# Two-layer modulated trunk: grouped-query attention, convolution module, squared-ReLU MLPs

A Trainium2 kernel in Tile, and a series of changes to it. Each change is traced through the code, then its result is given.

Layer 0 normalises and modulates the tokens, runs 16-head attention over 256 context and 512 token keys, and applies an MLP; layer 1 replaces attention by a gated 31-tap depthwise convolution with LayerNorm and Silu. The residual lives in eight feature-major tiles x[j] of 128 by 512, with tokens stored as four phases of 128 so that the convolution becomes shifted Toeplitz matmuls plus a few end taps added on VectorE. Weights stream through wraw, are split into F32R high and low parts, mostly in whl, and each product with these parts is three TensorE matmuls accumulated in PSUM, mostly in banks that rotate over the tags "mm" (3 slots) and "pv" (2 slots). ScalarE evaluates the transcendentals from table sets preloaded in program order, and VectorE and GpSimd do the elementwise work. The framework derives the semaphores from the tile accesses, and in the attention loop a manual schedule covers TensorE, ScalarE and VectorE.

## The inputs

The reference program's inputs, by name, type and shape:

~~~text
x: float32 [1, 512, 1024]
c: float32 [1, 1024]
ctx: float32 [1, 256, 1024]
c_ctx: float32 [1024]
norm1_g: float32 [2, 1024]
norm2_g: float32 [2, 1024]
mod_w: float32 [2, 1024, 6144]
mod_b: float32 [2, 6144]
mlp_up: float32 [2, 1024, 4096]
mlp_down: float32 [2, 4096, 1024]
gqa_w_qkv: float32 [1, 1024, 1536]
gqa_q_g: float32 [1, 64]
gqa_k_g: float32 [1, 64]
gqa_w_o: float32 [1, 1024, 1024]
conv_w_pw1: float32 [1, 1024, 2048]
conv_b_pw1: float32 [1, 2048]
conv_w_dw: float32 [1, 31, 1024]
conv_b_dw: float32 [1, 1024]
conv_ln_g: float32 [1, 1024]
conv_ln_b: float32 [1, 1024]
conv_w_pw2: float32 [1, 1024, 1024]
conv_b_pw2: float32 [1, 1024]
diff_w_qkv: float32 [0, 1024, 3072]
diff_q_g: float32 [0, 64]
diff_k_g: float32 [0, 64]
diff_lam_q1: float32 [0, 64]
diff_lam_k1: float32 [0, 64]
diff_lam_q2: float32 [0, 64]
diff_lam_k2: float32 [0, 64]
diff_subln_g: float32 [0, 128]
diff_w_o: float32 [0, 1024, 1024]
swa_w_qkv: float32 [0, 1024, 1536]
swa_q_g: float32 [0, 64]
swa_k_g: float32 [0, 64]
swa_sink: float32 [0, 16]
swa_w_o: float32 [0, 1024, 1024]
~~~

## The kernel

This version passes the check below. Parts that the changes do not touch are left out, as marked.

~~~python
from contextlib import ExitStack
import numpy as np
import concourse.bass as bass
import concourse.tile as tile
from concourse import mybir
from concourse._compat import with_exitstack
F32 = mybir.dt.float32
F32R = mybir.dt.float32r
AF = mybir.ActivationFunctionType
ALU = mybir.AluOpType
AX = mybir.AxisListType
PSUM = bass.MemoryType.PSUM
P = 128
D = 1024
NT = D // P
SEQ = 512
CTX = 256
DFF = 4096
HD = 64
NH = 16
NKV = 4
NKEY = CTX + SEQ
NKT = NKEY // P
TAPS = 31
PAD = TAPS // 2
EPS = 1e-6
NPH = 4
NGRP = D * NPH // P
NBLK = 7
SHUF = 2
OFFJ = 6
LASTD = 3
KVCUT = [2, 3, 4]
NU = 16
SPLIT = (3,)
POOLW = (11, 12, 13, 43, 44, 56)
WOT = ((4, 4, 0), (0, 0, 0))
FULL = [t for t in range(NKT) if t not in SPLIT]
B0 = 1
SHORT = (0, 1, 2, 4)
def taps_of(blocks):
    return [(NPH * sh + d + PAD, d, sh) for sh in range(-4, 5) for d in range(1 - NPH, NPH)
            if sh + 4 in blocks and 0 <= NPH * sh + d + PAD < TAPS]
ENDS = taps_of([0, 8])
ALL_ENDS = ENDS + taps_of([B0])
PAR = [("cc", 16), ("b01", 16), ("modb", 96), ("n1g", 16), ("n2g", 16), ("bpw1", 16), ("bdw", 8), ("lng", 8), ("lnb", 8), ("bpw2", 8), ("wend", NT * len(ALL_ENDS))]
POFF = {}
_o = 0
for _n, _w in PAR:
    POFF[_n] = (_o, _w)
    _o += _w
NPAR = _o
HS = [slice(0, 256), slice(256, 512)]
CST = [("ident", P), ("sel", 2), ("cos", 4 * 32), ("sin", 4 * 32), ("qg", HD), ("kg", HD), ("i32", 32)]
COFF = {}
# ... lines 56 to 59 left out
NCST = _o
@with_exitstack
def trunk(ctx: ExitStack, tc: tile.TileContext, par, cst, xT, cT, modp, modt, wqkv, wo, up, down, pw1, wtoe, pw2, out):
    nc = tc.nc
    pers = ctx.enter_context(tc.tile_pool(name="pers", bufs=1))
    wraw = ctx.enter_context(tc.tile_pool(name="wraw", bufs=2))
    whl = ctx.enter_context(tc.tile_pool(name="whl", bufs=4))
    sm = ctx.enter_context(tc.tile_pool(name="sm", bufs=4))
    tp = ctx.enter_context(tc.tile_pool(name="tp", bufs=1))
    def tmp(n=512, dt=F32):
        return tp.tile([P, n], dt, tag="t", name="t", bufs=6)
    ps = ctx.enter_context(tc.tile_pool(name="ps", bufs=1, space=PSUM))
    rr = [0]
    def mm_bank():
        i = rr[0] % 5
        rr[0] += 1
        if i < 3:
            return ps.tile([P, 512], F32, tag="mm", name="mm", bufs=3)
        return ps.tile([P, 512], F32, tag="pv", name="pv", bufs=2)
    def sn_bank():
        return ps.tile([P, 512], F32, tag="sn", name="sn", bufs=2)
    def ms_bank():
        return ps.tile([P, 512], F32, tag="ms", name="ms", bufs=1)
    par_t = pers.tile([P, NPAR], F32, name="par_t")
    nc.sync.dma_start(par_t, par)
    def pcol(name, i=0, n=1):
        o, _ = POFF[name]
        return par_t[:, o + i:o + i + n]
    cst_t = pers.tile([P, NCST], F32, name="cst_t")
    ident = cst_t[:, 0:P]
    sel = cst_t[0:4, P:P + 2]
    ones = pers.tile([P, P], F32, name="ones")
    nc.vector.memset(ones, 1.0)
    inv_d = pers.tile([P, P], F32, name="inv_d")
    nc.vector.memset(inv_d, 1.0 / D)
    ones_r = pers.tile([P, P], F32R, name="ones_r")
    nc.scalar.copy(ones_r, ones)
    def act_set(name):
        tc.keep_in_program_order(nc.scalar.preload_act_table_set(name))
    act_set("natural_log_exp_and_others")
    sil = pers.tile([P, NT, 2], F32, name="sil")
    sil4 = pers.tile([P, NT * 4 + 96], F32R, name="sil4")
# ... lines 102 to 111 left out
    spare = [pers.tile([P, SEQ], F32, tag=f"{n}{j}", name="m2") for j in range(4, NT) for n in ("hh", "hl")]
    extra = [None, 0]
    def split_parts(raw, pos):
# ... lines 115 to 118 left out
        def part(i, eng=nc.gpsimd if pos in POOLW else nc.vector):
            hi = pool.tile([P, 1024], F32R, tag="whi", name="whi", bufs=4)
            lo = pool.tile([P, 1024], F32R, tag="wlo", name="wlo", bufs=4)
            r = raw[:, i * 1024:(i + 1) * 1024]
            nc.scalar.copy(hi, r)
            eng.tensor_tensor(out=lo, in0=r, in1=hi.bitcast(F32), op=ALU.subtract)
            res.append((hi, lo))
        def at(o, n):
            hi, lo = res[o // 1024]
            o %= 1024
            return hi[:, o:o + n], lo[:, o:o + n]
        return lambda *e: part(0, *e), lambda *e: part(1, *e), at
    def split(raw, pos):
        first, second, at = split_parts(raw, pos)
        first()
        second()
        return at
# ... lines 136 to 141 left out
    def mlp_order():
        seq = [("u", 0), ("u", 1)]
        for g in range(8):
            seq.append(("d", g))
            if g + 2 < 8:
                seq.append(("u", g + 2))
        return seq
    mlp_end = []
    def mlp_w(l):
        for kind, g in mlp_order():
            for i in range(2):
                wlist.append(up[l, 2 * g + i] if kind == "u" else down[l, g, i])
        mlp_end.append(len(wlist))
# ... lines 155 to 162 left out
    def w_load():
        raw = wraw.tile([P, 2048], F32, tag="raw", name="raw")
        nc.sync.dma_start(raw, wlist[wpos[0]])
        wpos[0] += 1
        return raw, wpos[0] - 1
    def w_fetch():
        if wpos[0] < len(wlist):
            wready.append(split(*w_load()))
    def w_next(ahead=1):
        while len(wready) < 1 + ahead and wpos[0] < len(wlist):
            w_fetch()
        return wready.pop(0)
    def w_prefetch(n):
        while len(wready) < n and wpos[0] < len(wlist):
            w_fetch()
    def rsqrt_small(v, n):
        s = sm.tile([P, 8], F32, tag="s1", name="s1")
        nc.scalar.activation(s[:, :n], v, AF.Ln)
        r0 = sm.tile([P, 8], F32, tag="s2", name="s2")
        nc.scalar.activation(r0[:, :n], s[:, :n], AF.Exp, scale=-0.5)
        t = sm.tile([P, 8], F32, tag="s3", name="s3")
        nc.vector.tensor_tensor(out=t[:, :n], in0=r0[:, :n], in1=r0[:, :n], op=ALU.mult)
        nc.vector.scalar_tensor_tensor(out=t[:, :n], in0=t[:, :n], scalar=-0.5, in1=v, op0=ALU.mult, op1=ALU.mult)
        r = sm.tile([P, 8], F32, tag="s4", name="s4")
        nc.vector.scalar_tensor_tensor(out=r[:, :n], in0=t[:, :n], scalar=1.5, in1=r0[:, :n], op0=ALU.add, op1=ALU.mult)
        return r
    def rstd_bcast(sqs, st, rb):
# ... lines 190 to 195 left out
        v = sm.tile([P, 8], F32, tag="s0", name="s0")
# ... lines 197 to 204 left out
    class SqAcc:
        def __init__(self, eng):
            self.t = [None, None]
            self.eng = eng
        def add(self, src, hf):
            s = tmp(256)
            nc.scalar.activation(s, src, AF.Square)
            if self.t[hf] is None:
                self.t[hf] = pers.tile([P, 256], F32, tag="sqa", name="sqa", bufs=4)
                self.eng.tensor_copy(self.t[hf], s)
            else:
                self.eng.tensor_tensor(out=self.t[hf], in0=self.t[hf], in1=s, op=ALU.add)
    def norm_half(sq, hf, A, B):
        if hf == 0:
            norm_half.sn = [sn_bank(), sn_bank()]
        rb = norm_half.sn[hf][:, 0:256]
        rstd_bcast([sq.t[hf]], norm_half.sn[hf][:, 256:258], rb)
        for j in range(NT):
            modulate(x[j][:, HS[hf]], rb, A(j), B(j), hh[j][:, HS[hf]], hl[j][:, HS[hf]], 256)
    def pair_gemm(evac, after, ticks=(0, 0, 0)):
        mod_run(ticks[0])
        ws = [w_next(1), w_next(1)]
        accs = [mm_bank() for _ in range(4)]
        for hf in range(2):
            hs = HS[hf]
            for k in range(NT):
                for i in range(4):
                    passes(accs[i][:, hs], *ws[i // 2](k * 256 + i % 2 * P, P), hh[k][:, hs], hl[k][:, hs],
                           k == 0, k == NT - 1)
            if evac is not None:
                for i in range(4):
                    evac(i, hf, accs[i][:, hs])
            mod_run(ticks[1 + hf])
            if after is not None:
                after(hf)
        return accs
    def modulate(src, rb, A, B, hi, lo, n):
        t = tmp()
        nc.vector.scalar_tensor_tensor(out=t[:, :n], in0=src, scalar=A, in1=rb[:, :n], op0=ALU.mult, op1=ALU.mult)
        nc.scalar.activation(hi, t[:, :n], AF.Identity, bias=B)
        nc.vector.scalar_tensor_tensor(out=lo, in0=t[:, :n], scalar=B, in1=hi.bitcast(F32), op0=ALU.add, op1=ALU.subtract)
    def passes(acc, ahi, alo, bhi, blo, first, last):
        nc.tensor.matmul(acc, lhsT=ahi, rhs=bhi, start=first, stop=False)
        nc.tensor.matmul(acc, lhsT=ahi, rhs=blo, start=False, stop=False)
        nc.tensor.matmul(acc, lhsT=alo, rhs=bhi, start=False, stop=last)
    mcol = pers.tile([P, 12, NT], F32, name="mcol")
    gcol = pers.tile([P, 12, NT], F32, name="gcol")
    modi = {}
    sbc = pers.tile([P, D], F32, name="sbc")
    def mod_slot(l, v):
        return l * 6 + v
    mod_raw = []
    def mod_fetch():
        if len(mod_raw) + mod_pos[0] < len(mod_units):
            idx, b, i = mod_units[mod_pos[0] + len(mod_raw)]
            raw = wraw.tile([P, 1024], F32, tag="mraw", name="mraw", bufs=2)
            nc.sync.dma_start(raw, modt[idx, b, :, i * 1024:(i + 1) * 1024])
            mod_raw.append(raw)
    def mod_unit(raw, idx, b, i, pool):
# ... lines 264 to 274 left out
        part = sm.tile([P, 4], F32, tag="mp", name="mp")
# ... lines 276 to 283 left out
    def mod_final(l, v):
        s = mod_slot(l, v)
        mb = pcol("modb", l * 48 + v * 8, 8)
        nc.vector.tensor_tensor(out=mcol[:, s], in0=mcol[:, s], in1=mb, op=ALU.add)
        if v in (1, 4):
            g = pcol("n1g" if v == 1 else "n2g", l * 8, 8)
            nc.vector.scalar_tensor_tensor(out=gcol[:, s], in0=mcol[:, s], scalar=1.0, in1=g, op0=ALU.add, op1=ALU.mult)
    MODV = [(0, 2), (0, 3), (0, 4), (0, 5)] + [(1, v) for v in range(6)]
    mod_units = [(i, b, h) for i in range(10) for b in range(4) for h in range(2)]
    mod_pos = [0]
    def mod_run(k, pool=None):
        for _ in range(k):
            if mod_pos[0] < len(mod_units):
                while len(mod_raw) < 2 and len(mod_raw) + mod_pos[0] < len(mod_units):
                    mod_fetch()
                u = mod_units[mod_pos[0]]
                mod_pos[0] += 1
                mod_unit(mod_raw.pop(0), *u, pool)
                mod_fetch()
    def col(l, v, j):
        return mcol[:, mod_slot(l, v), j:j + 1]
    def acol(l, v, j):
        return gcol[:, mod_slot(l, v), j:j + 1]
    def relu2(mp, at, key, acc):
        r = tmp()
        nc.scalar.activation(r, acc, AF.Relu)
        ah = mp.tile([P, SEQ], F32R, tag="ah", name="ah", bufs=10)
        al = mp.tile([P, SEQ], F32R, tag="al", name="al", bufs=10)
        nc.scalar.activation(ah, r, AF.Square)
        a = tmp()
        nc.vector.tensor_tensor(out=a, in0=acc, in1=r, op=ALU.mult)
        nc.vector.tensor_tensor(out=al, in0=a, in1=ah.bitcast(F32), op=ALU.subtract)
        at[key] = (ah, al)
    def mlp(l, after):
        final = after is None
        sq = SqAcc(nc.vector)
        with tc.tile_pool(name=f"mlp{l}", bufs=1) as mp:
            at = {}
            extra[0], extra[1] = mp, mlp_end[l]
            for kind, g in mlp_order():
                if kind == "u" and g == 0:
                    accs = pair_gemm(None, None)
                    for i in range(4):
                        relu2(mp, at, i, accs[i])
                        mod_run(1)
                elif kind == "u":
                    for i in range(2):
                        w = w_next()
                        accs = [mm_bank() for _ in range(2)]
                        for k in range(NT):
                            for m in range(2):
                                passes(accs[m], *w(k * 256 + m * P, P), hh[k], hl[k], k == 0, k == NT - 1)
                        for m in range(2):
                            relu2(mp, at, g * 4 + i * 2 + m, accs[m])
                            mod_run(1)
                elif g < 7 or final:
                    for i in range(2):
                        w = w_next()
                        for m in range(4):
                            if m % 2 and l == 0:
                                mod_run(1)
                            j = i * 4 + m
                            parts = [slice(0, SEQ)]
                            if g == 7 and j == NT - 1:
                                parts = HS
                            for hs in parts:
                                acc = mm_bank()
                                for k in range(4):
                                    ah, al = at[g * 4 + k]
                                    passes(acc[:, hs], *w(k * 512 + m * P, P), ah[:, hs], al[:, hs], k == 0, k == 3)
                                nc.vector.scalar_tensor_tensor(out=x[j][:, hs], in0=acc[:, hs], scalar=col(l, 5, j),
                                                               in1=x[j][:, hs], op0=ALU.mult, op1=ALU.add)
                                if g == 7:
                                    nc.sync.dma_start(out[:, j, hs], x[j][:, hs])
                else:
                    ws = [w_next(1), w_next(1)]
                    w_prefetch(2)
                    for hf in range(2):
                        hs = HS[hf]
                        for j in range(NT):
                            acc = mm_bank()
                            for k in range(4):
                                ah, al = at[g * 4 + k]
                                passes(acc[:, hs], *ws[j // 4](k * 512 + j % 4 * P, P), ah[:, hs], al[:, hs], k == 0, k == 3)
                            nc.vector.scalar_tensor_tensor(out=x[j][:, hs], in0=acc[:, hs], scalar=col(l, 5, j),
                                                           in1=x[j][:, hs], op0=ALU.mult, op1=ALU.add)
                            sq.add(x[j][:, hs], hf)
                        after(sq, hf)
            extra[0] = None
    with ExitStack() as st0:
        ap = st0.enter_context(tc.tile_pool(name="ap", bufs=1))
        def mod_load(b, v, dst):
            res = []
            o = 0
            for t in dst:
                n = t.shape[1]
                nc.sync.dma_start(t, modp[b * 2 + v][:, o:o + n])
                res += [t[:, q:q + 512] for q in range(0, n, 512)]
                o += n
            return res
        def q4_pair():
            return [ap.tile([P, 1024], F32, tag="q4", name="mraw0", bufs=4) for _ in range(2)]
        mvq = {}
        def mod_prep(b, v, qs):
            for q in qs:
                raw = mraw0[b][v][q]
                hi = ap.tile([P, 512], F32R, tag="u", name="mhi", bufs=NU)
                lo = ap.tile([P, 512], F32R, tag="u", name="mlo", bufs=NU)
                nc.scalar.copy(hi, raw)
                eng = nc.vector if q % 2 or (b, v, q) == (0, 1, 2) else nc.gpsimd
                last = eng.tensor_tensor(out=lo, in0=raw, in1=hi.bitcast(F32), op=ALU.subtract)
                if eng is nc.gpsimd:
                    mvq["pool"] = last
                mvq[b, v, q] = hi, lo
        def mod_mv(b, v, qs):
            pr = mrow(b, v)[0:96]
            for q in qs:
                for e in range(2):
                    k = 2 * q + e
                    for i, w in enumerate(mvq[b, v, q]):
                        nc.tensor.matmul(pr, lhsT=sil4[:, 4 * k:4 * k + 96], rhs=w[:, e * 256:(e + 1) * 256],
                                         start=k == 0 and i == 0, stop=k == NT - 1 and i == 1)
        ab = pers.tile([P, 4, 2, 2, 2], F32, name="ab")
# ... lines 407 to 409 left out
        n1h = pers.tile([P, 8], F32, name="n1h")
        nc.vector.tensor_scalar(out=n1h, in0=pcol("n1g", 0, 8), scalar1=-0.5, scalar2=None, op0=ALU.mult)
        eps_t = pers.tile([P, 1], F32, name="eps_t")
        nc.vector.memset(eps_t, EPS)
        def mrow(b, v):
            if v == 0 and b % 2:
                return col_bank[:, 256:512]
            return row_bank[:, v * 256:(v + 1) * 256]
# ... lines 418 to 435 left out
            def fine():
                nc.vector.tensor_tensor(out=t, in0=r, in1=r, op=ALU.mult)
                yield
                nc.vector.scalar_tensor_tensor(out=t, in0=acc, scalar=EPS, in1=t, op0=ALU.add, op1=ALU.mult)
                yield
                nc.vector.scalar_tensor_tensor(out=r, in0=t, scalar=-3.0, in1=r, op0=ALU.add, op1=ALU.mult)
                yield
            return fine()
        cx, cx2 = [], []
        for i in range(4):
            t = ap.tile([P, 2 * CTX], F32, tag="u", name="cx", bufs=NU)
# ... lines 447 to 450 left out
        for j in range(NT):
            t = ap.tile([P, SEQ], F32, tag="kk", name="x0", bufs=8)
            nc.sync.dma_start(t, xT[:, j])
            x0.append(t)
        raw0 = wraw.tile([P, 2048], F32, tag="raw", name="raw")
# ... lines 456 to 460 left out
        early = [whl.tile([P, 1024], F32, tag=tag, name="m1", bufs=4) for tag in ("whi", "wlo")]
        mraw0.append([mod_load(1, 0, [wraw.tile([P, 1024], F32, tag="mraw", name="mraw", bufs=2) for _ in range(2)]),
# ... lines 463 to 466 left out
        rbc_s = ap.tile([P, CTX], F32, name="rbc_s")
        rbx_s = ap.tile([P, SEQ], F32, tag="vt", name="rbx_s")
# ... lines 469 to 471 left out
        def mod_t(b):
            del work[:], ts_[:]
            for j in (2 * b, 2 * b + 1):
                hh.append(pers.tile([P, SEQ], F32R, tag=f"hh{j}", name=f"hh{j}"))
                hl.append(pers.tile([P, SEQ], F32R, tag=f"hl{j}", name=f"hl{j}"))
                h = ap.tile([P, 2, CTX], F32R, tag="u", name="hc", bufs=NU)
# ... lines 478 to 484 left out
        def mod_hl():
            for t, (src, rb, n, hi, lo, A, B) in zip(ts_, work):
                nc.scalar.activation(hi, t[:, :n], AF.Identity, bias=B)
            for t, (src, rb, n, hi, lo, A, B) in zip(ts_, work):
                nc.vector.scalar_tensor_tensor(out=lo, in0=t[:, :n], scalar=B, in1=hi.bitcast(F32),
                                               op0=ALU.add, op1=ALU.subtract)
# ... lines 491 to 502 left out
        ET = mybir.EngineType
# ... lines 504 to 580 left out
        tq = ap.tile([P, 4, 2, HD], F32, name="tq")
        tk = ap.tile([P, 4, 2, HD], F32, name="tk")
# ... lines 583 to 594 left out
        def vview(t):
            return t.rearrange("p t (a b d) -> p t a b d", a=2, b=3)
        vt = ap.tile([P, len(FULL), 6 * HD], F32, tag="vt", name="vt")
        nc.gpsimd.memset(vview(vt)[:, :, :, 1, :], 1.0)
        if SPLIT:
            vh = ap.tile([P, len(SPLIT), 6 * HD], F32R, name="vh")
            vl = ap.tile([P, len(SPLIT), 6 * HD], F32R, name="vl")
# ... lines 602 to 604 left out
        for t in range(NKT // 2):
            kt2 = ap.tile([P, 2, NKV, HD], F32, tag="u", name="knat", bufs=NU)
            knat += [kt2[:, 0], kt2[:, 1]]
        qnat = [ap.tile([P, NH * HD], F32, tag="q4", name="qnat", bufs=4).rearrange("p (h d) -> p h d", d=HD) for t in range(4)]
        k1 = [ap.tile([P, NKEY], F32R, tag="kk", name=f"k1_{i}", bufs=8) for i in range(NKV)]
        k2 = [ap.tile([P, NKEY], F32R, tag="kk", name=f"k2_{i}", bufs=8) for i in range(NKV)]
        def head_rstd(acc, nh):
            s = tmp()
            nc.scalar.activation(s[:, :nh * HD], acc[:, :nh * HD], AF.Square)
            ss = sm.tile([P, 8], F32, tag="s0", name="s0")
            nc.vector.tensor_reduce(out=ss[:, :nh], in_=s[:, :nh * HD].rearrange("p (h d) -> p h d", d=HD),
                                    op=ALU.add, axis=AX.X)
            nc.vector.tensor_scalar(out=ss[:, :nh], in0=ss[:, :nh], scalar1=1.0 / HD, scalar2=EPS,
                                    op0=ALU.mult, op1=ALU.add)
            return rsqrt_small(ss[:, :nh], nh)
        def rope(acc, nh, tab, dst):
            n = nh * HD
            raw = tmp()
# ... lines 623 to 631 left out
            nc.vector.tensor_tensor(out=dst[:, :, 32:64], in0=m[1][:, :, 0:32], in1=m[0][:, :, 32:64], op=ALU.add)
        def scale_heads(dst, r, nh):
            return nc.gpsimd.tensor_tensor(out=dst, in0=dst, in1=r[:, :nh].unsqueeze(2).to_broadcast([P, nh, HD]), op=ALU.mult)
        def qkv_gemm(acc, hi_of, lo_of, ws):
            for half in range(2):
                for kk in range(4):
                    k = half * 4 + kk
                    w1, w2 = ws[half](kk * 512, 512)
                    nc.tensor.matmul(acc, lhsT=hi_of(k), rhs=w1, start=k == 0, stop=False)
                    nc.tensor.matmul(acc, lhsT=hi_of(k), rhs=w2, start=False, stop=False)
                    nc.tensor.matmul(acc, lhsT=lo_of(k), rhs=w1, start=False, stop=k == NT - 1)
# ... lines 643 to 681 left out
        def q_prep(pr):
            tps = ms_bank()
            for tt in range(4):
                nc.tensor.transpose(out=tps[:, tt * P:(tt + 1) * P],
                                    in_=qnat[tt][:, 2 * pr:2 * pr + 2, :].rearrange("p h d -> p (h d)"),
                                    identity=ident)
            qt[pr] = ap.tile([P, SEQ], F32, tag="u", name="qt", bufs=NU)
            nc.scalar.copy(qt[pr], tps)
        def q_copy(pr, e):
            q1 = ap.tile([P, SEQ], F32R, tag="u", name="q1", bufs=NU)
            q2 = ap.tile([P, SEQ], F32R, tag="u", name="q2", bufs=NU)
            src = qt[pr][e * HD:(e + 1) * HD]
            nc.vector.tensor_copy(q2[0:HD], src)
            nc.scalar.copy(q1[0:HD], src)
            nc.vector.tensor_tensor(out=q1[HD:2 * HD], in0=src, in1=q2[0:HD].bitcast(F32), op=ALU.subtract)
            qs[2 * pr + e] = (q1, q2)
        def row_max(h, tt):
            q1, _ = qs[h]
            kv = h // 4
            if tt == 0:
                nmx[h] = sm.tile([P, 4, 2], F32, tag="nm", name="nm")
            for b in range(2):
                sn = sn_bank()
                nc.tensor.matmul(sn[:, :384], lhsT=q1[:, tt * P:(tt + 1) * P], rhs=k1[kv][:, b * 384:(b + 1) * 384],
                                 start=True, stop=True)
                nc.vector.tensor_reduce(out=nmx[h][:, tt, b:b + 1], in_=sn[:, :384], op=ALU.max, axis=AX.X)
        def max_diag(h):
            nm = sm.tile([P, 4], F32, tag="nn", name="nn")
            nc.vector.tensor_reduce(out=nm, in_=nmx.pop(h), op=ALU.max, axis=AX.X, negate=True)
            dg = tmp(512, F32R)
            nc.vector.tensor_tensor(
                out=dg.rearrange("p (t q) -> p t q", t=4), in0=ident.unsqueeze(1).to_broadcast([P, 4, P]),
                in1=nm.unsqueeze(2).to_broadcast([P, 4, P]), op=ALU.mult)
            return dg
        def max_row(h, dg):
            mb = ms_bank()
            nc.tensor.matmul(mb, lhsT=ones_r, rhs=dg, start=True, stop=True)
            nc.scalar.copy(qs[h][1][HD:HD + 1], mb[HD:HD + 1])
# ... lines 720 to 738 left out
        def scores(h, t):
            q1, q2 = qs[h]
            kv = h // 4
            s = ps.tile([P, 512], F32, tag="mm", name="mm", bufs=3)
            nc.tensor.matmul(s, lhsT=k1[kv][:, t * P:(t + 1) * P], rhs=q1, start=True, stop=False)
            nc.tensor.matmul(s, lhsT=k2[kv][0:HD + 1, t * P:(t + 1) * P], rhs=q2[0:HD + 1], start=False, stop=True)
            p_ = ap.tile([P, SEQ], F32, tag="u", name="pp", bufs=NU)
# ... lines 746 to 748 left out
            hl_ = whl.tile([P, 1024], F32R, tag="whi" if SPLIT.index(t) % 2 else "wlo", name="phl")
            nc.scalar.activation(hl_[:, 0:512], s, AF.Exp, scale=1.0 / 8.0)
            return p_, hl_
        def split_p(p_, hl_):
            if hl_ is not None:
                nc.vector.tensor_tensor(out=hl_[:, 512:1024], in0=p_, in1=hl_[:, 0:512].bitcast(F32), op=ALU.subtract)
        def weigh(h, t, pv, p_, hl_):
            kv = h // 4
            i = (kv // 2 * 3 + kv % 2) * HD
            if hl_ is None:
                f = FULL.index(t)
                nc.tensor.matmul(pv, lhsT=vt[:, f, i:i + P], rhs=p_, start=t == 0, stop=t == NKT - 1)
            else:
                f = SPLIT.index(t)
                passes(pv, vh[:, f, i:i + P], vl[:, f, i:i + P], hl_[:, 0:512], hl_[:, 512:1024], t == 0, t == NKT - 1)
        opair = {}
        tasks = {}
        def later(g, fn):
            tasks.setdefault(g, []).append(fn)
        def finish(g, h, pv):
            qs.pop(h)
            e = h % 2
            if e == 0:
                opair[0] = [ap.tile([P, SEQ], F32, tag="u", name=n, bufs=NU) for n in ("dn", "ou")]
# ... lines 773 to 777 left out
            if e == 1:
                j = h // 2
                rd = ap.tile([P, SEQ], F32, tag="u", name="rd", bufs=NU)
                def recip():
                    nc.scalar.activation(rd, dn, AF.Ln)
                    nc.scalar.activation(rd, rd, AF.Exp, scale=-1.0)
                def newton():
                    nc.vector.tensor_tensor(out=dn, in0=dn, in1=rd, op=ALU.mult)
                    nc.vector.scalar_tensor_tensor(out=rd, in0=dn, scalar=-2.0, in1=rd, op0=ALU.add, op1=ALU.mult)
                def scale():
                    nc.vector.scalar_tensor_tensor(out=ou, in0=ou, scalar=-1.0, in1=rd, op0=ALU.mult, op1=ALU.mult)
                def hi():
                    nc.scalar.copy(hh[j], ou)
                def lo():
                    fin[0] = nc.vector.tensor_tensor(out=hl[j], in0=ou, in1=hh[j].bitcast(F32), op=ALU.subtract)
                last = h == NH - 1
# ... lines 794 to 799 left out
        with tc.manual_schedule(engines={mybir.EngineType.PE, mybir.EngineType.Activation, mybir.EngineType.DVE}):
            for g in range(NH * NKT + 3):
                h, t = divmod(g, NKT)
                if h < NH:
                    if t == 0:
                        pvs[h] = ps.tile([P, 512], F32, tag="pv", name="pv", bufs=2)
# ... lines 806 to 838 left out
    def proj_residual(l, v, after):
        sq = SqAcc(nc.vector)
        for half in range(2):
            def evac(i, hf, acc):
                j = half * 4 + i
                hs = HS[hf]
                nc.vector.scalar_tensor_tensor(out=x[j][:, hs], in0=acc, scalar=col(l, v, j), in1=x[j][:, hs],
                                               op0=ALU.mult, op1=ALU.add)
                sq.add(x[j][:, hs], hf)
            pair_gemm(evac, (lambda hf: after(sq, hf)) if half else None, WOT[half] if l == 0 else (0, 0, 0))
    def norm_mlp(l):
        return lambda sq, hf: norm_half(sq, hf, lambda j: acol(l, 4, j), lambda j: col(l, 3, j))
    def norm_conv(sq, hf):
        norm_half(sq, hf, lambda j: acol(1, 1, j), lambda j: col(1, 0, j))
    xp = ctx.enter_context(tc.tile_pool(name="xp", bufs=1))
    x = [xp.tile([P, SEQ], F32, name=f"x{j}") for j in range(NT)]
    for j in range(NT):
        nc.sync.dma_start(x[j], xT[:, j])
    proj_residual(0, 2, norm_mlp(0))
    mlp(0, norm_conv)
    mod_run(80)
    with ExitStack() as st1:
        cp = st1.enter_context(tc.tile_pool(name="cp", bufs=1))
        act_set("sigmoid_and_others")
        gb = sm.tile([P, 8], F32, tag="gb", name="gb", bufs=1)
        nc.vector.tensor_tensor(out=gb, in0=mcol[:, mod_slot(1, 2)], in1=pcol("bpw2", 0, 8), op=ALU.mult)
        wt = cp.tile([P, NGRP, NBLK * NPH], F32, name="wt")
        nc.sync.dma_start(wt, wtoe)
        z = []
        us, ugs = [], []
        zsum = cp.tile([P, SEQ], F32, name="zsum")
        cb = cp.tile([P, SEQ], F32, name="cb")
        qs = cp.tile([P, SEQ], F32, name="qs")
        ds_ = cp.tile([P, SEQ], F32, name="ds_")
        inv_h = cp.tile([P, P], F32, name="inv_h")
        nc.gpsimd.memset(inv_h, 2.0 / D)
        i32 = cst_t[:, COFF["i32"][0]:COFF["i32"][0] + 32]
        def end_taps(j, dst):
            src = ugs[j].rearrange("p (s i) -> p s i", s=NPH)
            dst = dst.rearrange("p (s i) -> p s i", s=NPH)
            for n, (k, d, sh) in enumerate(ALL_ENDS if j in SHORT else ENDS):
                so = slice(max(0, -d), NPH - max(0, d))
                si = slice(so.start + d, so.stop + d)
                io = slice(max(0, -sh), P - max(0, sh))
                ii = slice(io.start + sh, io.stop + sh)
                nc.vector.scalar_tensor_tensor(out=dst[:, so, io], in0=src[:, si, ii], scalar=pcol("wend", j * len(ALL_ENDS) + n),
                                               in1=dst[:, so, io], op0=ALU.mult, op1=ALU.add)
        def conv(j):
            u = us[j]
            cv = ps.tile([P, 512], F32, tag="pv", name="pv", bufs=2)
            last = j == NT - 1
            cvs = [cv] * NPH
            if last:
                cvs[LASTD:] = [mm_bank()] * (NPH - LASTD)
            zj = cp.tile([P, SEQ], F32, name=f"z{j}")
            off = None
            if j >= OFFJ:
                off = cp.tile([P, SEQ], F32, tag="off", name="off", bufs=2)
                nc.vector.tensor_scalar(out=off, in0=cb, scalar1=-1.0, scalar2=None, op0=ALU.mult)
                end_taps(j, off)
            for gq in range(4):
                tz = cp.tile([P, NBLK, P], F32, tag="tz", name="tz", bufs=5)
                b0 = 1 if j in SHORT else 0
                nc.vector.tensor_tensor(
                    out=tz[:, b0:].rearrange("p b (s c) -> p (b s) c", s=NPH),
                    in0=i32.unsqueeze(1).to_broadcast([P, (NBLK - b0) * NPH, 32]),
                    in1=wt[:, j * 4 + gq, b0 * NPH:].unsqueeze(2).to_broadcast([P, (NBLK - b0) * NPH, 32]), op=ALU.mult)
                for b in range(b0, NBLK):
                    nc.tensor.matmul(cvs[gq][:, gq * P:(gq + 1) * P], lhsT=tz[:, b], rhs=u[:, gq, b + B0:b + B0 + P],
                                     start=b == b0, stop=b == NBLK - 1)
            z.append(zj)
            for s in range(NPH):
                for gq in range(4):
                    ch = slice(gq * 32, (gq + 1) * 32)
                    dst, src = zj[ch, s * P:(s + 1) * P], cvs[gq][s * 32:(s + 1) * 32, gq * P:(gq + 1) * P]
                    if last and gq < LASTD:
                        nc.vector.scalar_tensor_tensor(out=dst, in0=src, scalar=pcol("bdw", j)[ch],
                                                       in1=off[ch, s * P:(s + 1) * P], op0=ALU.add, op1=ALU.add)
                    else:
                        nc.scalar.activation(dst, src, AF.Identity, bias=pcol("bdw", j)[ch])
                if last and s % 2:
                    center(j, s // 2, off)
            if off is None:
                end_taps(j, zj)
            if j < 4:
                if j == 0:
                    nc.gpsimd.tensor_copy(zsum, zj)
                else:
                    nc.gpsimd.tensor_tensor(out=zsum, in0=zsum, in1=zj, op=ALU.add)
                if j == 3:
                    m = ms_bank()
                    nc.tensor.matmul(m, lhsT=inv_h, rhs=zsum, start=True, stop=True)
                    nc.scalar.copy(cb, m)
                    for i in range(8):
                        center(i // 2, i % 2)
            elif not last:
                for hf in range(2):
                    center(j, hf, off)
        def center(j, hf, off=None):
            hs = HS[hf]
            if off is None:
                nc.vector.tensor_tensor(out=z[j][:, hs], in0=z[j][:, hs], in1=cb[:, hs], op=ALU.subtract)
            else:
                ch = slice(LASTD * 32 if j == NT - 1 else 0, P)
                nc.vector.tensor_tensor(out=z[j][ch, hs], in0=z[j][ch, hs], in1=off[ch, hs], op=ALU.add)
            s = tmp(256)
            nc.scalar.activation(s, z[j][:, hs], AF.Square)
            if j == 0:
                nc.vector.tensor_copy(qs[:, hs], s)
                nc.vector.tensor_copy(ds_[:, hs], z[j][:, hs])
            else:
                nc.vector.tensor_tensor(out=ds_[:, hs], in0=ds_[:, hs], in1=z[j][:, hs], op=ALU.add)
                nc.vector.tensor_tensor(out=qs[:, hs], in0=qs[:, hs], in1=s, op=ALU.add)
        for j in range(NT):
            if j == 0:
                accs4 = pair_gemm(None, None)
            if j < 2:
                accs = accs4[2 * j:2 * j + 2]
            else:
                w = w_next()
                accs = [mm_bank() for _ in range(2)]
                for k in range(NT):
                    for m in range(2):
                        passes(accs[m], *w(k * 256 + m * P, P), hh[k], hl[k], k == 0, k == NT - 1)
            sg = tmp()
            nc.scalar.activation(sg, accs[1], AF.Sigmoid, bias=pcol("bpw1", 8 + j))
            u = cp.tile([P, 4, P + 8], F32, tag="u", name="u", bufs=3)
            nc.gpsimd.memset(u[:, :, 0:4], 0.0)
            nc.gpsimd.memset(u[:, :, P + 4:], 0.0)
            ug = cp.tile([P, SEQ], F32, tag="ug", name="ug", bufs=3)
            nc.vector.scalar_tensor_tensor(out=ug, in0=accs[0], scalar=pcol("bpw1", j), in1=sg, op0=ALU.add, op1=ALU.mult)
            ugs.append(ug)
            for gq in range(4):
                for s in range(NPH):
                    dst, src = u[s * 32:(s + 1) * 32, gq, 4:P + 4], ug[gq * 32:(gq + 1) * 32, s * P:(s + 1) * P]
                    if gq < SHUF:
                        nc.scalar.copy(dst, src)
                    else:
                        nc.gpsimd.tensor_copy(dst, src)
            us.append(u)
            nc.scalar.activation(x[j], x[j], AF.Identity, bias=gb[:, j:j + 1])
            if j:
                conv(j - 1)
        act_set("natural_log_exp_and_others")
        conv(NT - 1)
        md, eq = sn_bank(), sn_bank()
        rs = [None, None]
        for hf in range(2):
            hs = HS[hf]
            nc.tensor.matmul(md[:, hs], lhsT=inv_d, rhs=ds_[:, hs], start=True, stop=True)
            nc.tensor.matmul(eq[:, hs], lhsT=inv_d, rhs=qs[:, hs], start=True, stop=True)
            m2 = tmp(256)
            nc.scalar.activation(m2, md[:, hs], AF.Square)
            var = cp.tile([P, 256], F32, name=f"var{hf}")
            nc.vector.scalar_tensor_tensor(out=var, in0=eq[:, hs], scalar=EPS, in1=m2, op0=ALU.add, op1=ALU.subtract)
            r0 = cp.tile([P, 256], F32, name=f"r0_{hf}")
            nc.scalar.activation(r0, var, AF.Ln)
# ... lines 996 to 998 left out
        for hf in range(2):
            hs = HS[hf]
            var, r0 = rs[hf]
            t = tmp(256)
            nc.vector.tensor_tensor(out=t, in0=r0, in1=r0, op=ALU.mult)
            nc.vector.tensor_tensor(out=t, in0=t, in1=var, op=ALU.mult)
            nc.vector.scalar_tensor_tensor(out=r0, in0=t, scalar=-3.0, in1=r0, op0=ALU.add, op1=ALU.mult)
            for j in range(NT):
                n = z[j][:, hs]
                nc.vector.tensor_tensor(out=n, in0=n, in1=md[:, hs], op=ALU.subtract)
                nc.vector.scalar_tensor_tensor(out=n, in0=n, scalar=-0.5, in1=r0, op0=ALU.mult, op1=ALU.mult)
                v = tmp(256)
                nc.scalar.activation(v, n, AF.Silu, bias=pcol("lnb", j), scale=pcol("lng", j))
                nc.scalar.copy(hh[j][:, hs], v)
                nc.gpsimd.tensor_tensor(out=hl[j][:, hs], in0=v, in1=hh[j][:, hs].bitcast(F32), op=ALU.subtract)
        act_set("natural_log_exp_and_others")
        proj_residual(1, 2, norm_mlp(1))
    mlp(1, None)
def _layout(inp):
    f = np.float32
    a = {k: np.asarray(v) for k, v in inp.items()}
    def cols(v):
        return np.ascontiguousarray(v.reshape(-1, P).T)
    par = np.zeros((P, NPAR), f)
    def put(name, v):
        o, w = POFF[name]
        par[:, o:o + w] = v
    cc = np.stack([a["c"].reshape(NT, P), a["c_ctx"].reshape(NT, P)], axis=2)
    put("cc", cc.transpose(1, 0, 2).reshape(P, 16))
    b01 = a["mod_b"][0][:2 * D].reshape(2, 4, 2, P)[::-1]
    put("b01", b01.transpose(3, 1, 0, 2).reshape(P, 16))
    put("modb", cols(a["mod_b"]))
    put("n1g", cols(a["norm1_g"]))
    put("n2g", cols(a["norm2_g"]))
    put("bpw1", cols(a["conv_b_pw1"]))
    put("bdw", cols(a["conv_b_dw"]))
    put("lng", cols(a["conv_ln_g"]))
    put("lnb", cols(a["conv_ln_b"]))
    put("bpw2", cols(a["conv_b_pw2"]))
    perm = np.concatenate([np.arange(0, HD, 2), np.arange(1, HD, 2)])
    cst = np.zeros((P, NCST), f)
    cst[:, :P] = np.eye(P, dtype=f)
    cst[:4, P:P + 2] = np.tile(np.eye(2, dtype=f), (2, 1))
    rows = SEQ // 64
    row = np.repeat(np.arange(rows, dtype=f), 64)
    col = np.tile(np.arange(64, dtype=f), rows)
    inv = (f(1.0) / np.power(f(10000.0), np.arange(0, 32, 2, dtype=f) / f(32))).astype(f)
    ang = np.concatenate([row[:, None] * inv, col[:, None] * inv], axis=-1).astype(f)
    for n, t in (("cos", np.cos(ang)), ("sin", np.sin(ang))):
        o, w = COFF[n]
        cst[:, o:o + w] = t.astype(f).reshape(P, 128)
    for n, k in (("qg", "gqa_q_g"), ("kg", "gqa_k_g")):
        o, w = COFF[n]
        cst[:, o:o + w] = a[k][0][perm][None, :]
    def fm(v):
        return np.ascontiguousarray(v.T.reshape(NT, P, -1).transpose(1, 0, 2))
    def ktile(w, n):
        kt = w.shape[0] // P
        return w.reshape(kt, P, -1, n).transpose(2, 1, 0, 3).reshape(-1, P, kt * n)
    mw = a["mod_w"]
    sh = ktile(mw[0][:, 0:D], 256)
    sc = ktile(mw[0][:, D:2 * D], 256)
    modp = np.ascontiguousarray(np.stack([sc, sh], axis=1).reshape(8, P, 2048))
    mv = [(0, 2), (0, 3), (0, 4), (0, 5)] + [(1, v) for v in range(6)]
    modt = np.stack([mw[l][:, v * D:(v + 1) * D].T.reshape(4, 2, P, D).transpose(0, 2, 1, 3).reshape(4, P, 2048)
                     for l, v in mv])
    hperm = np.concatenate([h * HD + perm for h in range(NH + NKV)] + [np.arange((NH + NKV) * HD, (NH + 2 * NKV) * HD)])
    wq = a["gqa_w_qkv"][0][:, hperm]
    wqkv = wq.reshape(2, 4, P, 3, 512).transpose(3, 0, 2, 1, 4).reshape(3, 2, P, 2048)
    upw = np.stack([ktile(a["mlp_up"][l], 256) for l in range(2)])
    dn = a["mlp_down"].reshape(2, 8, 4, P, 2, 512).transpose(0, 1, 4, 3, 2, 5).reshape(2, 8, 2, P, 2048)
    w1 = a["conv_w_pw1"][0].reshape(NT, P, 2, NT, P).transpose(3, 1, 0, 2, 4).reshape(NT, P, 2048)
    cst[:, COFF["i32"][0]:] = np.tile(np.eye(32, dtype=f), (NPH, 1))
    wd = a["conv_w_dw"][0]
    wt = np.zeros((NPH, 32, NGRP, NBLK, NPH), f)
    for si in range(NPH):
        for b in range(NBLK):
            for so in range(NPH):
                k = NPH * (b + B0 - 4) + si - so + PAD
                if 0 <= k < TAPS:
                    wt[si, :, :, b, so] = wd[k].reshape(NGRP, 32).T
    wt = wt.reshape(P, NGRP, NBLK * NPH)
    put("wend", wd[[k for k, _, _ in ALL_ENDS]].reshape(len(ALL_ENDS), NT, P).transpose(2, 1, 0).reshape(P, -1))
    res = {
        "par": par, "cst": cst,
        "xT": fm(a["x"][0].reshape(P, NPH, D).transpose(1, 0, 2).reshape(SEQ, D)), "cT": fm(a["ctx"][0]).reshape(P, NT * CTX),
        "modp": modp, "modt": modt, "wqkv": wqkv, "wo": ktile(a["gqa_w_o"][0], 256),
        "up": upw, "down": dn, "pw1": w1, "wtoe": wt, "pw2": ktile(a["conv_w_pw2"][0], 256),
    }
    return {k: np.ascontiguousarray(v) for k, v in res.items()}
_ORDER = ["par", "cst", "xT", "cT", "modp", "modt", "wqkv", "wo", "up", "down", "pw1", "wtoe", "pw2"]
def kernel(**inputs):
# ... lines 1091 to 1095 left out
    for name in _ORDER:
        v = lay[name]
        arrays[f"in_{name}_dram"] = v
        args.append(nc.dram_tensor(f"in_{name}_dram", v.shape, mybir.dt.from_np(v.dtype), kind="ExternalInput").ap())
    args.append(nc.dram_tensor("out_0_dram", (P, NT, SEQ), F32, kind="ExternalOutput").ap())
# ... lines 1101 to 1103 left out
    o = r.results[0]["out_0_dram"]
    return np.ascontiguousarray(o.reshape(P, NT, NPH, P).transpose(3, 2, 1, 0)).reshape(1, SEQ, D)
~~~

## The check

Each version is built for the chip and then run in the instruction-level simulator with its race detector on. The run must end, and the outputs must be finite and agree with the reference within bounds. A version can fail by a data race (a PSUM bank conflict among them), a semaphore race, a deadlock, NaN or inf, wrong values, a read of memory that it has not written, or a refusal by the build. The simulator fills memory that was never written with NaN and refuses most reads of bytes that still belong to an earlier tile. Tile gives a tile its slot at its first write; tiles of one tag take their slots in the order in which the code first writes them, while other ready work may be reordered; a deadlock over slots is found when the kernel is built.

## Change 1, to the kernel above

~~~diff
--- before.py
+++ after.py
@@ -32,18 +32,11 @@
 LASTD = 3
 KVCUT = [2, 3, 4]
 NU = 16
-SPLIT = (3,)
+SPLIT = (1, 4)
 POOLW = (11, 12, 13, 43, 44, 56)
 WOT = ((4, 4, 0), (0, 0, 0))
 FULL = [t for t in range(NKT) if t not in SPLIT]
-B0 = 1
-SHORT = (0, 1, 2, 4)
-def taps_of(blocks):
-    return [(NPH * sh + d + PAD, d, sh) for sh in range(-4, 5) for d in range(1 - NPH, NPH)
-            if sh + 4 in blocks and 0 <= NPH * sh + d + PAD < TAPS]
-ENDS = taps_of([0, 8])
-ALL_ENDS = ENDS + taps_of([B0])
-PAR = [("cc", 16), ("b01", 16), ("modb", 96), ("n1g", 16), ("n2g", 16), ("bpw1", 16), ("bdw", 8), ("lng", 8), ("lnb", 8), ("bpw2", 8), ("wend", NT * len(ALL_ENDS))]
+PAR = [("cc", 16), ("b01", 16), ("modb", 96), ("n1g", 16), ("n2g", 16), ("bpw1", 16), ("bdw", 8), ("lng", 8), ("lnb", 8), ("bpw2", 8), ("wend", 48)]
 POFF = {}
 _o = 0
 for _n, _w in PAR:
@@ -876,13 +869,14 @@
         def end_taps(j, dst):
             src = ugs[j].rearrange("p (s i) -> p s i", s=NPH)
             dst = dst.rearrange("p (s i) -> p s i", s=NPH)
-            for n, (k, d, sh) in enumerate(ALL_ENDS if j in SHORT else ENDS):
-                so = slice(max(0, -d), NPH - max(0, d))
-                si = slice(so.start + d, so.stop + d)
-                io = slice(max(0, -sh), P - max(0, sh))
-                ii = slice(io.start + sh, io.stop + sh)
-                nc.vector.scalar_tensor_tensor(out=dst[:, so, io], in0=src[:, si, ii], scalar=pcol("wend", j * len(ALL_ENDS) + n),
-                                               in1=dst[:, so, io], op0=ALU.mult, op1=ALU.add)
+            for n in range(6):
+                d = n % 3 + 1
+                lo, hi = slice(0, NPH - d), slice(d, NPH)
+                if n < 3:
+                    out, a = dst[:, lo, 4:], src[:, hi, :P - 4]
+                else:
+                    out, a = dst[:, hi, :P - 4], src[:, lo, 4:]
+                nc.vector.scalar_tensor_tensor(out=out, in0=a, scalar=pcol("wend", j * 6 + n), in1=out, op0=ALU.mult, op1=ALU.add)
         def conv(j):
             u = us[j]
             cv = ps.tile([P, 512], F32, tag="pv", name="pv", bufs=2)
@@ -898,14 +892,13 @@
                 end_taps(j, off)
             for gq in range(4):
                 tz = cp.tile([P, NBLK, P], F32, tag="tz", name="tz", bufs=5)
-                b0 = 1 if j in SHORT else 0
                 nc.vector.tensor_tensor(
-                    out=tz[:, b0:].rearrange("p b (s c) -> p (b s) c", s=NPH),
-                    in0=i32.unsqueeze(1).to_broadcast([P, (NBLK - b0) * NPH, 32]),
-                    in1=wt[:, j * 4 + gq, b0 * NPH:].unsqueeze(2).to_broadcast([P, (NBLK - b0) * NPH, 32]), op=ALU.mult)
-                for b in range(b0, NBLK):
-                    nc.tensor.matmul(cvs[gq][:, gq * P:(gq + 1) * P], lhsT=tz[:, b], rhs=u[:, gq, b + B0:b + B0 + P],
-                                     start=b == b0, stop=b == NBLK - 1)
+                    out=tz.rearrange("p b (s c) -> p (b s) c", s=NPH),
+                    in0=i32.unsqueeze(1).to_broadcast([P, NBLK * NPH, 32]),
+                    in1=wt[:, j * 4 + gq].unsqueeze(2).to_broadcast([P, NBLK * NPH, 32]), op=ALU.mult)
+                for b in range(NBLK):
+                    nc.tensor.matmul(cvs[gq][:, gq * P:(gq + 1) * P], lhsT=tz[:, b], rhs=u[:, gq, b + 1:b + 1 + P],
+                                     start=b == 0, stop=b == NBLK - 1)
             z.append(zj)
             for s in range(NPH):
                 for gq in range(4):
@@ -1074,11 +1067,11 @@
     for si in range(NPH):
         for b in range(NBLK):
             for so in range(NPH):
-                k = NPH * (b + B0 - 4) + si - so + PAD
+                k = NPH * (b - 3) + si - so + PAD
                 if 0 <= k < TAPS:
                     wt[si, :, :, b, so] = wd[k].reshape(NGRP, 32).T
     wt = wt.reshape(P, NGRP, NBLK * NPH)
-    put("wend", wd[[k for k, _, _ in ALL_ENDS]].reshape(len(ALL_ENDS), NT, P).transpose(2, 1, 0).reshape(P, -1))
+    put("wend", wd[[0, 1, 2, 30, 29, 28]].reshape(6, NT, P).transpose(2, 1, 0).reshape(P, 48))
     res = {
         "par": par, "cst": cst,
         "xT": fm(a["x"][0].reshape(P, NPH, D).transpose(1, 0, 2).reshape(SEQ, D)), "cT": fm(a["ctx"][0]).reshape(P, NT * CTX),
~~~

The change gives keys SPLIT (1, 4), has every channel tile use all NBLK blocks in conv, and reduces wend to six end taps per tile. Two things are to be checked: whether each of the 31 taps is applied exactly once between wt and the slices and weights of end_taps, and whether vh, vl and the "phl" tiles in both whl tags obtain their space.

Token 4*i + s sits at phase s, index i, so output phase so and tap k require 4*sh + si = k - 15 + so: one solution, with sh from -4 to 4. Block b reads `u[:, gq, b + 1:b + 1 + P]`; the 4 leading zeros make that sh = b - 3, as in `wt`, and seven blocks cover -3 to 3. Shift -4 leaves taps 0, 1, 2 for d = 1, 2, 3; shift 4 leaves 30, 29, 28. The `end_taps` slices and `wd[[0, 1, 2, 30, 29, 28]]` follow that order, so each tap is applied once.

`vt` loses 1536 bytes per partition, `vh` and `vl` gain 1536 each, and wend loses 224. The printed tiles then total about 209,000 bytes, under the 208 KiB usable in the Trainium skill's "SBUF — State Buffer". Each head writes one "phl" in "wlo" (t = 1) and one in "whi" (t = 4). `part` claims both tags equally, so "whi" has the room that "wlo" had, and `weigh` on the same tile frees it.

Verdict: it passes the check.

Result: the version passed the check.

## Change 2, on top of change 1

~~~diff
--- before.py
+++ after.py
@@ -29,11 +29,10 @@
 NBLK = 7
 SHUF = 2
 OFFJ = 6
-LASTD = 3
 KVCUT = [2, 3, 4]
 NU = 16
-SPLIT = (1, 4)
-POOLW = (11, 12, 13, 43, 44, 56)
+SPLIT = (3,)
+POOLW = (11, 12, 13, 43, 44)
 WOT = ((4, 4, 0), (0, 0, 0))
 FULL = [t for t in range(NKT) if t not in SPLIT]
 PAR = [("cc", 16), ("b01", 16), ("modb", 96), ("n1g", 16), ("n2g", 16), ("bpw1", 16), ("bdw", 8), ("lng", 8), ("lnb", 8), ("bpw2", 8), ("wend", 48)]
@@ -335,19 +334,14 @@
                         for m in range(4):
                             if m % 2 and l == 0:
                                 mod_run(1)
+                            acc = mm_bank()
+                            for k in range(4):
+                                passes(acc, *w(k * 512 + m * P, P), *at[g * 4 + k], k == 0, k == 3)
                             j = i * 4 + m
-                            parts = [slice(0, SEQ)]
-                            if g == 7 and j == NT - 1:
-                                parts = HS
-                            for hs in parts:
-                                acc = mm_bank()
-                                for k in range(4):
-                                    ah, al = at[g * 4 + k]
-                                    passes(acc[:, hs], *w(k * 512 + m * P, P), ah[:, hs], al[:, hs], k == 0, k == 3)
-                                nc.vector.scalar_tensor_tensor(out=x[j][:, hs], in0=acc[:, hs], scalar=col(l, 5, j),
-                                                               in1=x[j][:, hs], op0=ALU.mult, op1=ALU.add)
-                                if g == 7:
-                                    nc.sync.dma_start(out[:, j, hs], x[j][:, hs])
+                            nc.vector.scalar_tensor_tensor(out=x[j], in0=acc, scalar=col(l, 5, j), in1=x[j],
+                                                           op0=ALU.mult, op1=ALU.add)
+                            if g == 7:
+                                nc.sync.dma_start(out[:, j], x[j])
                 else:
                     ws = [w_next(1), w_next(1)]
                     w_prefetch(2)
@@ -881,9 +875,7 @@
             u = us[j]
             cv = ps.tile([P, 512], F32, tag="pv", name="pv", bufs=2)
             last = j == NT - 1
-            cvs = [cv] * NPH
-            if last:
-                cvs[LASTD:] = [mm_bank()] * (NPH - LASTD)
+            cvs = [cv, cv, cv, mm_bank() if last else cv]
             zj = cp.tile([P, SEQ], F32, name=f"z{j}")
             off = None
             if j >= OFFJ:
@@ -899,20 +891,18 @@
                 for b in range(NBLK):
                     nc.tensor.matmul(cvs[gq][:, gq * P:(gq + 1) * P], lhsT=tz[:, b], rhs=u[:, gq, b + 1:b + 1 + P],
                                      start=b == 0, stop=b == NBLK - 1)
-            z.append(zj)
             for s in range(NPH):
                 for gq in range(4):
                     ch = slice(gq * 32, (gq + 1) * 32)
                     dst, src = zj[ch, s * P:(s + 1) * P], cvs[gq][s * 32:(s + 1) * 32, gq * P:(gq + 1) * P]
-                    if last and gq < LASTD:
+                    if last and gq < 3:
                         nc.vector.scalar_tensor_tensor(out=dst, in0=src, scalar=pcol("bdw", j)[ch],
                                                        in1=off[ch, s * P:(s + 1) * P], op0=ALU.add, op1=ALU.add)
                     else:
                         nc.scalar.activation(dst, src, AF.Identity, bias=pcol("bdw", j)[ch])
-                if last and s % 2:
-                    center(j, s // 2, off)
             if off is None:
                 end_taps(j, zj)
+            z.append(zj)
             if j < 4:
                 if j == 0:
                     nc.gpsimd.tensor_copy(zsum, zj)
@@ -922,26 +912,26 @@
                     m = ms_bank()
                     nc.tensor.matmul(m, lhsT=inv_h, rhs=zsum, start=True, stop=True)
                     nc.scalar.copy(cb, m)
-                    for i in range(8):
-                        center(i // 2, i % 2)
-            elif not last:
-                for hf in range(2):
-                    center(j, hf, off)
-        def center(j, hf, off=None):
-            hs = HS[hf]
-            if off is None:
-                nc.vector.tensor_tensor(out=z[j][:, hs], in0=z[j][:, hs], in1=cb[:, hs], op=ALU.subtract)
+                    for i in range(4):
+                        center(i)
             else:
-                ch = slice(LASTD * 32 if j == NT - 1 else 0, P)
-                nc.vector.tensor_tensor(out=z[j][ch, hs], in0=z[j][ch, hs], in1=off[ch, hs], op=ALU.add)
-            s = tmp(256)
-            nc.scalar.activation(s, z[j][:, hs], AF.Square)
-            if j == 0:
-                nc.vector.tensor_copy(qs[:, hs], s)
-                nc.vector.tensor_copy(ds_[:, hs], z[j][:, hs])
-            else:
-                nc.vector.tensor_tensor(out=ds_[:, hs], in0=ds_[:, hs], in1=z[j][:, hs], op=ALU.add)
-                nc.vector.tensor_tensor(out=qs[:, hs], in0=qs[:, hs], in1=s, op=ALU.add)
+                center(j, off)
+        def center(j, off=None):
+            for hf in range(2):
+                hs = HS[hf]
+                if off is None:
+                    nc.vector.tensor_tensor(out=z[j][:, hs], in0=z[j][:, hs], in1=cb[:, hs], op=ALU.subtract)
+                else:
+                    ch = slice(96 if j == NT - 1 else 0, P)
+                    nc.vector.tensor_tensor(out=z[j][ch, hs], in0=z[j][ch, hs], in1=off[ch, hs], op=ALU.add)
+                s = tmp(256)
+                nc.scalar.activation(s, z[j][:, hs], AF.Square)
+                if j == 0:
+                    nc.vector.tensor_copy(qs[:, hs], s)
+                    nc.vector.tensor_copy(ds_[:, hs], z[j][:, hs])
+                else:
+                    nc.vector.tensor_tensor(out=qs[:, hs], in0=qs[:, hs], in1=s, op=ALU.add)
+                    nc.vector.tensor_tensor(out=ds_[:, hs], in0=ds_[:, hs], in1=z[j][:, hs], op=ALU.add)
         for j in range(NT):
             if j == 0:
                 accs4 = pair_gemm(None, None)
@@ -972,8 +962,8 @@
             nc.scalar.activation(x[j], x[j], AF.Identity, bias=gb[:, j:j + 1])
             if j:
                 conv(j - 1)
+        conv(NT - 1)
         act_set("natural_log_exp_and_others")
-        conv(NT - 1)
         md, eq = sn_bank(), sn_bank()
         rs = [None, None]
         for hf in range(2):
~~~

The change restores SPLIT to (3,), drops position 56 from POOLW, stores mlp outputs whole, centers each tile only after full evacuation, and moves the table preload behind conv(NT - 1). Two things are to be checked: whether center handles every half of every z[j] once, adding off only to rows still lacking it, and whether every activation around the moved act_set finds its function in the active set.

`center(i)` runs for i = 0 to 3 once `cb` exists, and `center(j, off)` for j = 4 to 7. Each call loops over both halves, giving 16 entries into `qs` and `ds_`, with j = 0 first to copy. `z.append(zj)` precedes every call that indexes it. Tiles 0 to 5 subtract `cb`. Tile 6 is evacuated without `off`, and slice(0, P) then adds it to all rows. In tile 7, gq < 3 adds `off` to rows 0 to 95 during evacuation, and slice(96, P) supplies the other 32.

After the last Sigmoid, the copies into `u`, the bias on `x[7]`, `conv(6)` and `conv(7)` give ScalarE only Identity, copy and Square. The Trainium skill's "ScalarE: Activation LUTs" names Identity and copy as fillers of every set, and `conv(3)` already runs Square under "sigmoid_and_others". The first Ln stands behind the moved `act_set`.

SPLIT (3,) saves 1536 bytes net and leaves one "phl" per head; position 56 only moves its subtractions from GpSimd to VectorE.

Verdict: it passes the check.

Result: the version passed the check.

## Change 3, to the kernel above

~~~diff
--- before.py
+++ after.py
@@ -931,10 +931,10 @@
                     nc.scalar.copy(cb, m)
                     for i in range(8):
                         center(i // 2, i % 2)
-            elif not last:
+            else:
                 for hf in range(2):
                     center(j, hf, off)
-        def center(j, hf, off=None):
+        def center(j, hf, off=None, ch=slice(0, P)):
             hs = HS[hf]
             if off is None:
                 nc.vector.tensor_tensor(out=z[j][:, hs], in0=z[j][:, hs], in1=cb[:, hs], op=ALU.subtract)
~~~

The change turns the elif not last branch at the end of conv into a plain else and adds a ch parameter to center. Two things are to be checked: whether each half of z[NT - 1] enters qs and ds_ exactly once, and whether the rows selected by ch inside center receive off exactly once for the last tile.

In `conv`, `last` is true for j = 7. Its evacuation loop calls `center(j, s // 2, off)` after s = 1 and after s = 3, which are half 0 and half 1. The tests `off is None` and `j < 4` are then both false, so control enters the new else, which calls `center(7, 0, off)` and `center(7, 1, off)`. Two halves thus get four calls. Each call adds to `ds_` and `qs`, which end with nine tile contributions, 1152 channels, while `inv_d` divides by 1024.

The new parameter selects nothing: with off given, `center` assigns `ch = slice(LASTD * 32 if j == NT - 1 else 0, P)` over it. Rows 0 to 95 received `off` once, in the evacuation for gq < LASTD. Rows 96 to 127 receive it in the first call for each half and again in the second, so channels 992 to 1023 carry -cb and their end taps twice.

`md`, `eq`, `var` and `r0` are wrong for every token, and `r0` scales all eight z tiles, so the output is wrong.

Verdict: it gives wrong values.

Result: the version gave wrong values.

~~~text
output 0 (1, 512, 1024): relative error 6.216e-02 (under 2e-2 is asked for); farthest at (0, 213, 492): 113.51130676269531 for 127.2564926147461
~~~

## Change 4, on top of change 1

~~~diff
--- before.py
+++ after.py
@@ -883,7 +883,7 @@
             last = j == NT - 1
             cvs = [cv] * NPH
             if last:
-                cvs[LASTD:] = [mm_bank()] * (NPH - LASTD)
+                cvs[2:] = [mm_bank(), mm_bank()]
             zj = cp.tile([P, SEQ], F32, name=f"z{j}")
             off = None
             if j >= OFFJ:
~~~

The change gives the last conv tile two separate banks from mm_bank, for channel groups 2 and 3, where one served group 3 alone. Two things are to be checked: whether the tags mm_bank returns at that point leave enough "pv" and "mm" slots while cv is still live, and whether group 2, still below LASTD, is evacuated from its own bank with off and bias added.

`mm_bank` yields "mm" three times and "pv" twice in every five calls, against bufs of 3 and 2, and `cv` holds one "pv" slot. If at most one call yields "pv", it fits beside cv. If both do, the bank for gq = 3 waits for a release. The readers of cv are the eight VectorE evacuations of gq 0 and 1, which need cv, off and the bias, never the waiting bank. Being ready, they may pass the blocked `center(j, s // 2, off)`, so no circle forms. Older banks are read by `sg`, `ug` and `conv(6)`. One more call only shifts the rotation: any four consecutive calls, as in `pair_gemm`, take at most three "mm" and two "pv".

Matmul and evacuation both index `cvs[gq][` with columns gq * P to (gq + 1) * P, so group 2 uses columns 256 to 383 of its own bank, opened by `start=b == 0`. As 2 < LASTD, VectorE adds pcol("bdw", j) and off to rows 64 to 95. `center` adds off only from row 96, so group 2 gets it once.

Verdict: it passes the check.

Result: the version passed the check.

## Change 5, to the kernel above

~~~diff
--- before.py
+++ after.py
@@ -32,7 +32,7 @@
 LASTD = 3
 KVCUT = [2, 3, 4]
 NU = 16
-SPLIT = (3,)
+SPLIT = (1, 4)
 POOLW = (11, 12, 13, 43, 44, 56)
 WOT = ((4, 4, 0), (0, 0, 0))
 FULL = [t for t in range(NKT) if t not in SPLIT]
~~~

The change makes key tiles 1 and 4, instead of tile 3, take the split high/low path in attention. Two things are to be checked: whether the larger vh and vl fit in SBUF beside the remaining pools with par_t at its present width, and whether "phl" tiles, now drawn from both "wlo" and "whi", get slots in an order that weight tiles in whl permit.

`FULL` falls from 5 to 4 of the 6 key tiles and SPLIT rises from 1 to 2, each entry being 6 * HD * 4 = 1536 bytes per partition. `vt` loses 1536 bytes while `vh` and `vl` gain 1536 each, a net growth of 1536. `par_t` stays at 312 columns, 1248 bytes. With `ap` open the printed tiles come to about 209,100 bytes, below the about 208 KiB that the Trainium skill's "SBUF — State Buffer" gives as usable.

`SPLIT.index(t) % 2` sends t = 1 to "wlo" and t = 4 to "whi", one "phl" per head in each tag. `part` claims one "whi" and one "wlo" per half of a raw tile, and `early` takes one of each, so weights load both tags alike and "whi" offers the slot that "wlo" already offered. The Exp that first writes a "phl" and the `weigh` that last reads it share h and t and need no later weight tile, so the slot returns within the attention loop. Start at t == 0 and stop at t == 5 stay on FULL tiles.

Verdict: it passes the check.

Result: the version passed the check.
